# A change to a kernel

A Trainium2 kernel in raw Bass. Each change is traced through the code before it is run; then its result is given, and at the end why.

## The inputs

From the reference program:

~~~python
D_MODEL = 1024
BATCH = 1
SEQ = 256
DEPTH = 2
N_META = 16
BLK = 128
PAD = BLK - N_META
ROPE_THETA = 10000.0
EPS = 1e-6
NEG = -1e30
FOX_HEADS = 8
FOX_DH = 64
MLA_HEADS = 8
MLA_NOPE = 64
MLA_ROPE = 32
MLA_V = 64
MLA_QLORA = 384
MLA_KVLORA = 256
SWA_HEADS = 8
SWA_KV_HEADS = 2
SWA_DH = 64
WINDOW = 128
BRANCH_W = 512
N_BRANCH = 3
SPLIT_SIZES = (
    FOX_HEADS * FOX_DH, FOX_HEADS * FOX_DH, FOX_HEADS * FOX_DH, FOX_HEADS, BRANCH_W,
    MLA_QLORA, MLA_KVLORA, MLA_ROPE, BRANCH_W,
    SWA_HEADS * SWA_DH, SWA_KV_HEADS * SWA_DH, SWA_KV_HEADS * SWA_DH, BRANCH_W,
    N_BRANCH * D_MODEL,
)
N_IN = sum(SPLIT_SIZES)
MIX_W = D_MODEL // 4
N_BRANCH_2 = 4
CHUNK = 64
ROPE_BASE = 10000.0
CONV_K = 4
RET_HEADS = 4
RET_DK = MIX_W // RET_HEADS
RET_DV = MIX_W // RET_HEADS
SSD_HEADS = 4
SSD_P = MIX_W // SSD_HEADS
SSD_N = 128
SSD_GROUPS = 2
SSD_CONV_CH = MIX_W + 2 * SSD_GROUPS * SSD_N
GLA_HEADS = 4
GLA_DK = MIX_W // (2 * GLA_HEADS)
GLA_DV = MIX_W // GLA_HEADS
def setup_inputs(seed=0):
    out = dict(first_inputs(seed))
    for name, value in second_inputs(seed + 1).items():
        if name != "x":
            out[name + "_2"] = value
    return out
def setup_inputs(seed=0):
    import zlib
    import numpy as np
    out = dict(_drawn_inputs(seed))
    spreads = {}
    factors = {'norm_g': 3.106,
     'g_cq': 8.0,
     'g_ckv': 6.299,
     'sinks': 5.607,
     'ret_norm_g_2': 20.437,
     'ssd_conv_b_2': 3.099,
     'ssd_norm_g_2': 11.948,
     'gla_b_alpha_2': 3.5,
     'gla_norm_g_2': 21.0,
     'ml_conv_b_2': 7.532,
     'ml_b_i_2': 64.0,
     'ml_norm_g_2': 22.315,
     'final_norm_g_2': 7.742,
     'ffn_norm_g_2': 6.651}
    for name, (base, spread) in spreads.items():
        noise = np.random.default_rng([zlib.crc32(name.encode()), seed]).standard_normal(out[name].shape)
        drawn = base * np.exp(spread * noise) if base else spread * noise
        out[name] = jnp.asarray(drawn.astype(out[name].dtype))
    for name, factor in factors.items():
        out[name] = (out[name] * factor).astype(out[name].dtype)
    return out
~~~

## The kernel

This version passes the check below. Parts that the changes do not touch are left out, as marked.

~~~python
from contextlib import ExitStack
import numpy as np
import concourse.bass as bass
from concourse import mybir
F32 = mybir.dt.float32
F32R = mybir.dt.float32r
U32 = mybir.dt.uint32
ALU = mybir.AluOpType
ACT = mybir.ActivationFunctionType
AX = mybir.AxisListType
P = 128
D = 1024
KT = D // P
DEPTH = 2
META = 16
SEQ = 256
TA = META + SEQ
EPS = 1e-6
NEG = -1e30
THETA = 10000.0
SLOT = 2080
NSLOT = 4
# ... lines 23 to 28 stand in the diff
EXPERTS = 8
NF = FF // P
CAP = 104
PASSES = -(-SEQ // CAP)
W2B = 384
# ... lines 34 to 38 left out
def constants():
# ... lines 40 to 44 left out
        at = sum(x.shape[1] for x in parts)
# ... lines 46 to 58 left out
    put("ident", np.eye(P, dtype=f))
# ... lines 60 to 69 left out
    for name, window in (("causal", TA), ("band", P)):
        m = np.zeros((P, 0), f)
        for q0, nq in TT:
            rel = (q0 + i)[:, None] - np.arange(q0 + nq)[None, :]
# ... lines 74 to 91 left out
def build(nc, a, consts, out, events):
    ccols, _, c_shared, c_first = constants()
    with ExitStack() as ctx:
# ... lines 95 to 102 left out
        at_tail = -(-(at_ring + first_block + sum(n for _, n in ccols.values()) - c_first + 620) // 8) * 8
# ... lines 104 to 119 left out
        def carve(*shape):
            n = int(np.prod(shape))
            top[0] += n
            first = top[0] - n
            assert top[0] <= limit and (first >= n_low or top[0] <= n_low), (first, n, limit)
            if first < n_low:
                return shaped(mem_low[:, first:top[0]], shape)
            return shaped(mem_high[:, first - n_low:top[0] - n_low], shape)
# ... lines 128 to 136 left out
        def high_places(*shape):
            _, v = carve_both(*shape)
            return v.bitcast(F32), v
        wring, wring_r = zip(*[carve_both(SLOT) for _ in range(NSLOT)])
        hring, hring_r = zip(*[high_places(SLOT) for _ in range(NHIGH)])
# ... lines 142 to 154 left out
        tsc = carve(4, TA)
# ... lines 156 to 158 left out
        def const(name, parts=P):
            at, n = ccols[name]
            if at < c_shared:
                return cs[0:parts, at:at + n]
            if at < c_first:
                return cs1[0:parts, at - c_shared:at - c_shared + n]
            return cs2[0:parts, at - c_first:at - c_first + n]
# ... lines 166 to 172 left out
        vf, vm, vw = carve(3, 512), carve(3, 512), carve(3, P)
        cqkv = gates[:, 0:5, :]
        raw1 = gates_r[:, 16:24, :].bitcast(F32), gates_r[:, 16:24, :], zs_r[:, 0:8, :]
        low_rank = gates_r[:, 5:10, :].bitcast(F32), gates_r[:, 5:10, :], gates_r[:, 10:15, :]
        top[0] = at_sq
        sm = [carve(432) for _ in range(2)]
        ptm = [carve(W2B) for _ in range(2)]
        ptx = [carve(TA) for _ in range(2)]
        assert top[0] <= at_sq + KT * TA
        late = asc.rearrange("p a b -> p (a b)")
        ptm += [late[:, W2B * i:W2B * (i + 1)] for i in range(2)]
        ptx += [late[:, 2 * W2B:2 * W2B + TA], tsc[:, 0, :]]
        top[0] = mark
        T = SEQ
        c_all = sum(n for _, n in ccols.values())
        gates2, gates2_r = carve_both(32, T)
        raw2 = gates2_r[:, 16:24, :].bitcast(F32), gates2_r[:, 16:24, :], gates2_r[:, 24:32, :]
        turned = gates2[:, 0:2, :]
# ... lines 191 to 206 left out
        aw = [carve(W2B) for _ in range(2)]
        seg = [carve(W2B) for _ in range(2)]
        agla = carve(4, W2B)
# ... lines 210 to 215 left out
        lx = [carve(T) for _ in range(2)]
        lq = [carve(T) for _ in range(2)]
        lk = [carve(T) for _ in range(2)]
        o2 = sq[:, :, 0:T]
        ytok = sq.rearrange("p a b -> p (a b)")[:, 0:2 * D].rearrange("p (t d) -> p t d", t=2)
        x2, h2 = x[:, :, META:TA], h[:, :, 0:T]
# ... lines 222 to 235 left out
        raw, raw_r = map(list, zip(*[carve_both(2048) for _ in range(6)]))
        top[0] = mark
        hi_f, hi_r = zip(*[high_places(2048) for _ in range(HI)])
        for _ in range(1):
# ... lines 240 to 244 left out
        for _ in range(1):
# ... lines 246 to 249 left out
        he_f, he_h = zip(*[high_places(KT, CAP) for _ in range(2)])
        he_l = [high_places(KT, CAP)[1] for _ in range(2)]
# ... lines 252 to 255 left out
        pall_f, pall_r = zip(*[high_places(2, CAP) for _ in range(2)])
# ... lines 257 to 267 left out
        banks = [ctx.enter_context(nc.psum_tensor(f"bank{i}", [P, 512], F32)) for i in range(8)]
        ACC = banks[0:2]
        SB = banks[2:4]
        TB = banks[4:6]
        XB = banks[6]
        OB = banks[7]
# ... lines 274 to 280 left out
        def sig(name, *key, by=1):
            s = family(name)
            counts[name] += by
            new[(name, *key)] = counts[name]
            value_of[0] = s, counts[name]
            return s, by
        def at(name, *key):
            return family(name), events.get((name, *key), 1)
# ... lines 289 to 324 left out
        def pput(name, n):
            pcol[name] = sum(k for _, k in pcol.values()), n
# ... lines 327 to 391 left out
        rope_no = {name: i for i, (name, _) in enumerate(R)}
# ... lines 393 to 397 left out
        def scores2(pe, l, i):
# ... lines 399 to 409 left out
            if m:
                row = (rowa, None, rowm)[m - 1]
                for c, i0 in ((0, 0), (256, P)):
                    ins = pe.matmul(TB[g % 2][:, c:c + T - i0], const("sel", 4)[:, hd * P:(hd + 1) * P],
                                    row[0:4, i0:T], start=True, stop=True)
            ins.then_inc(*sig("s2_full", g))
        def pv2(pe, l, i):
# ... lines 417 to 426 left out
            for bank, lhs in ((OB, lambda t: vtok[:, m, t, 64 * hd:64 * hd + 64]), (XB, lambda t: const("ones")[:, 0:64])):
                if bank is OB or m == 3:
                    for t, c, i0 in ((0, 0, 0), (1, 256, P)):
                        ins = pe.matmul(bank[o0:o0 + 64, i0:T], lhs(t), w[:, c:c + T - i0],
                                        start=(t == 0), stop=(t == 1), skip_group_check=True)
            if hd % 2:
                if m == 3:
                    ins = pe.matmul(XB[:, 256:512], const("selpair", 4)[:, (hd // 2) * P:(hd // 2 + 1) * P],
                                    rowe[0:4, :], start=True, stop=True, skip_group_check=True)
                ins.then_inc(*sig("o2_full", g // 2))
        def levels2(pe, l, n):
# ... lines 438 to 442 left out
            for t in range(2 if n < 8 else 1):
                for hd in range(4):
                    k_, q_ = lk[n % 2][32 * hd:32 * hd + 32, :], lq[n % 2][32 * hd:32 * hd + 32, :]
                    q0 = t * P if n < 8 else P
                    ins = pe.matmul((*SB, *TB)[hd][:, t * P:(t + 1) * P], k_[:, t * P:(t + 1) * P], q_[:, q0:q0 + P],
                                    start=True, stop=True)
            ins.then_inc(*sig("level_full", l, n))
        YB = [*SB, *TB]
        UB = [(XB, OB), (ACC[0], ACC[1])]
        STEPS = [(2 * c, 2) for c in range(10)] + [(20, 1), (21, 1)]
        def up_parts(F, m):
            c, (f0, nf) = next((c, s_) for c, s_ in enumerate(STEPS) if s_[0] <= F < s_[0] + s_[1])
            raw = mring[c % 3][:, 2048 * m:2048 * m + KT * nf * P].rearrange("p (k c) -> p k c", k=KT)
            rest = (v[:, KT * P * m:KT * P * (m + 1)].rearrange("p (k c) -> p k c", k=KT)
                    for v in (*(r_[(splits_before_ffn[0] + F) % NHIGH] for r_ in (hring, hring_r)),
                              wring_r[(chunks_before_ffn[0] + F) % NSLOT]))
            return c, raw[:, :, (F - f0) * P:(F - f0 + 1) * P], *rest
        def mlp(pe, l, total):
# ... lines 461 to 471 left out
            for c, (f0, nf) in enumerate(STEPS):
                for f in range(nf):
                    F = f0 + f
# ... lines 475 to 489 left out
                    for m, k, i in order:
                        if F == 0 and (m, k, i) == (0, 0, 1):
                            total(TB[1], ("ffn", l), sq[:, 0, :], T)
                        _, _, _, high, low = up_parts(F, m)
# ... lines 494 to 502 left out
                if c:
                    down(c - 1)
# ... lines 505 to 524 stand in the diff
            kind, hd = g % 24 // 8, g % 8
            for i in (g, g + 1):
                pe.wait_ge(*at("pt_act", i))
                pe.wait_ge(*at("pt_dve", i))
# ... lines 529 to 538 stand in the diff
        def rope_tile(name):
            return 2 * (name[0] == "rk") + name[2]
        def first_row(l):
            return META if l == DEPTH - 1 else 0
# ... lines 543 to 561 left out
        def moe_pe(pe, gemm, open_group):
# ... lines 563 to 573 left out
            for t in range(2):
                ins = pe.matmul(XB[:, t:t + 1], sq[:, 0, t * P:(t + 1) * P], const("ones")[:, 0:1], start=True, stop=True)
            ins.then_inc(*sig("token_sums", 0))
            for t in range(2):
                for c in range(2):
                    for k in range(4):
                        ins = pe.transpose(YB[2 * t + c][:, k * P:(k + 1) * P], gained(4 * c + k)[:, t * P:(t + 1) * P],
                                           const("ident"))
# ... lines 582 to 585 left out
            gemm(("place", 1), [(const("ones"), sel0), (tri, sel1)], lambda b: b[:, 0:8])
            gemm(("total",), [(const("ones"), sel0), (const("ones"), sel1)], lambda b: b[:, 0:8])
            pe.wait_ge(*evacuated("total"))
            def gather(p, e):
                pe.wait_ge(family("m_pall"), p * EXPERTS + e + 1)
                for j in range(2):
                    for t in range(2):
                        for part in (htok_h, htok_l):
                            ins = pe.matmul((XB, OB)[j][0:CAP, :], pall_r[e % 2][:, t, :], part[:, t, 512 * j:512 * j + 512],
                                            start=(t == 0 and part is htok_h), stop=(t == 1 and part is htok_l))
                    ins.then_inc(family("m_picked"), 1)
            def spread(p, e):
                pe.wait_ge(family("m_picked_out"), p * 2 * EXPERTS + 2 * e + 2)
                for j in range(2):
                    for k in range(4):
                        ins = pe.transpose((XB, OB)[j][:, k * CAP:(k + 1) * CAP],
                                           picked[0:CAP, (4 * j + k) * P:(4 * j + k + 1) * P], const("ident", CAP)[:, 0:CAP])
                    if j:
                        for t in range(2):
                            ins = pe.matmul(OB[0:CAP, 4 * CAP:4 * CAP + 1], pall_f[e % 2][:, t, :],
                                            route[:, 5, 8 * t + e:8 * t + e + 1], start=(t == 0), stop=(t == 1))
                    ins.then_inc(family("m_gathered"), 1)
            def slot_turn(p, e):
                pe.wait_ge(family("m_he"), p * 2 * EXPERTS + min(2 * e + 4, 2 * EXPERTS))
                for t in range(2):
                    ins = pe.transpose(XB[0:CAP, t * P:(t + 1) * P], pall_f[e % 2][:, t, :], const("ident"))
                ins.then_inc(family("m_gt_full"), 1)
            def up(p, g):
# ... lines 614 to 618 left out
                for half in range(2):
                    n = up_tile(g, half)
                    pe.wait_ge(family("m_split"), p * TILES + n + 1)
                    for k in range(4):
                        kk = 4 * half + k
                        for i, (h_, w_) in enumerate(((he_h, hi_r[n % HI]), (he_h, raw_r[n % RAW]), (he_l, hi_r[n % HI]))):
# ... lines 625 to 627 left out
            def turn(p, g):
                pe.wait_ge(family("m_hidden"), p * UPS + g + 1)
                for f in range(2):
                    ins = pe.transpose(TB[g % 2][:, f * CAP:(f + 1) * CAP], act_e[0:CAP, g % 2, f * P:(f + 1) * P],
                                       const("ident", CAP)[:, 0:CAP])
                ins.then_inc(family("m_turned"), 1)
            def down(p, d):
# ... lines 635 to 640 left out
                for f in range(2):
                    for half in range(2):
                        at_ = f * D + 512 * half
                        for i, (a_, w_) in enumerate(((act_h, hi_r[n % HI]), (act_h, raw_r[n % RAW]), (act_l, hi_r[n % HI]))):
# ... lines 645 to 648 left out
            def scatter(p, e, r):
# ... lines 650 to 654 left out
                for j in range(2):
                    for part in (ye_h, ye_l):
                        ins = pe.matmul((XB, OB)[r % 2][:, j * T:(j + 1) * T], part[0:CAP, (2 * r + j) * P:(2 * r + j + 1) * P],
# ... lines 658 to 693 left out
        def moe_act(act):
            A, cp = nc.scalar.activation, nc.scalar.copy
            act.wait_ge(*at("token_sums", 0))
            A(token_root, XB[:, 0:2], ACT.Sqrt, bias=eps[:, 0:1], scale=1.0 / D).then_inc(*sig("token_root", 0))
# ... lines 698 to 705 left out
            def high(p, n):
                act.wait_ge(family(f"m_raw{n % RAW}"), p * (16 * TILES // RAW) + 16 * (n // RAW + 1))
                act.wait_ge(*tile_done(p, n - HI))
                cp(hi_r[n % HI], raw[n % RAW]).then_inc(family("m_high"), 1)
# ... lines 710 to 713 left out
            def picked_out(p, e):
                for j in range(2):
                    act.wait_ge(family("m_picked"), p * 2 * EXPERTS + 2 * e + j + 1)
                    cp(picked[0:CAP, 512 * j:512 * j + 512], (XB, OB)[j][0:CAP, :]).then_inc(family("m_picked_out"), 1)
# ... lines 718 to 722 left out
            def y_high(p, e):
                act.wait_ge(*tile_done(p, down_tile(HALF * e + HALF - 1)))
                for j in range(2):
                    cp(ye_h[0:CAP, 512 * j:512 * j + 512], SB[j][0:CAP, :]).then_inc(family("m_y_high"), 1)
            def body(p):
                for s in range(UPS + 2):
# ... lines 729 to 744 left out
                    if c == 0 and e:
                        act.wait_ge(family("m_gt_full"), p * EXPERTS + e)
                        cp(gt_r[0:CAP, :], XB[0:CAP, 0:T]).then_inc(family("m_gt"), 1)
# ... lines 748 to 751 left out
                    if s >= 2:
                        act.wait_ge(family("m_turned"), p * UPS + s - 1)
                        cp(act_h[:, s % 2, :], TB[s % 2][:, 0:2 * CAP]).then_inc(family("m_act_high"), 1)
# ... lines 755 to 758 left out
        def moe_dve(dve, st):
# ... lines 760 to 840 left out
            def add(p, e, r):
                dve.wait_ge(family("m_scattered"), p * 4 * EXPERTS + 4 * e + r + 1)
                v = x2[:, 2 * r:2 * r + 2, :]
                TTn(v, (XB, OB)[r % 2][:, :].rearrange("p (j c) -> p j c", j=2), v, ALU.add).then_inc(family("m_added"), 1)
            def body(p):
                place(p, 0)
                for s in range(UPS + 2):
# ... lines 848 to 867 left out
                    if s >= 2:
                        dve.wait_ge(family("m_act_high"), p * UPS + s - 1)
                        TTn(act_l[:, s % 2, :], TB[s % 2][:, 0:2 * CAP], act_f[:, s % 2, :], ALU.subtract)\
# ... lines 871 to 890 left out
        def _(pe):
# ... lines 892 to 897 left out
            def gemm(name, mms, out, chunk=None):
                bank = open_group(name)
                for i, (lhsT, rhs) in enumerate(mms):
                    ins = pe.matmul(out(bank), lhsT, rhs, start=(i == 0), stop=(i == len(mms) - 1))
# ... lines 902 to 904 left out
            def chunk(pieces):
# ... lines 906 to 908 left out
                return n, [wring[n % NSLOT][:, o:o + k * c].rearrange("p (k c) -> p k c", k=k) for o, k, c, _ in pieces]
# ... lines 910 to 912 left out
            def split_pieces(src, kt, c, cuts):
                n, first = len(chunks), len(tiles)
                chunks.append([(0, kt, c, src.rearrange("(k p) c -> p k c", p=P))])
                splits.append((n, kt, c, first))
                tiles.extend((len(splits) - 1, c0, c1) for c0, c1 in zip(cuts, cuts[1:]))
                high, low = hring_r[(len(splits) - 1) % NHIGH], wring_r[n % NSLOT]
                return n, first, *(v[:, 0:kt * c].rearrange("p (k c) -> p k c", k=kt) for v in (high, low))
            seen = [-1]
            def gemm3(name, ch, c0, m, operands, out, slots=tuple(range(KT)), key=None, src=(hh, hl)):
# ... lines 922 to 926 left out
                bank = open_group(name)
                kinds = ((high, src[0], "h_high"), (high, src[1], "h_ready"), (low, src[0], None))
                kt = range(len(slots))
                order = [(k, i) for k in kt for i in range(3)]
                if key is not None:
                    order = [(k, i) for k in kt for i in (0, 2)] + [(k, 1) for k in kt]
                for k, i in order:
# ... lines 934 to 937 left out
                    ins = pe.matmul(out(bank), lhsT, rhs, start=((k, i) == order[0]), stop=((k, i) == order[-1]))
# ... lines 939 to 945 left out
            def gemm3_two(names, ch, cols, m, lo, n, key, src=(hh, hl), between=None):
# ... lines 947 to 953 left out
                for part in ((0, 1), (2,)):
                    if part == (2,) and between:
                        between()
                    for name, bank, c0 in zip(names, two, cols):
                        for k in range(KT):
                            for i in part:
# ... lines 960 to 962 left out
                                ins = pe.matmul(bank[0:m, lo:n], w_[:, k, c0:c0 + m], h_[:, k, lo:n],
# ... lines 964 to 973 left out
            def total(bank, key, acc, n):
                pe.wait_ge(*at("squares_added", key, bank is OB))
                pe.matmul(bank[:, 0:n], const("ones"), acc[:, 0:n], start=True, stop=True)\
                    .then_inc(*sig("sum_full", bank is OB, key))
            def feat3(name, ch, c0, m, n, lo=0, **kw):
                gemm3(name, ch, c0, m, lambda w_, h_: (w_, h_[:, lo:n]), lambda b: b[0:m, lo:n], **kw)
            def tok3(name, ch, c0, m, t0, nt, **kw):
                gemm3(name, ch, c0, m, lambda w_, h_: (h_[:, t0:t0 + nt], w_), lambda b: b[0:nt, 0:m], **kw)
# ... lines 982 to 984 left out
            for j in range(KT):
                bank = open_group(("xt", j))
                for t, (t0, nt) in enumerate(TT):
                    ins = pe.transpose(bank[:, t0:t0 + nt], xs[0:nt, t * D + j * P:t * D + (j + 1) * P],
                                       const("ident", nt)[:, 0:nt])
                ins.then_inc(*sig(f"acc_full{j % 2}", "xt", j))
            def rope2(name):
                pe.wait_ge(*evacuated(*name))
                gemm(("rot", *name), [(const("rot64"), asc[:, rope_tile(name), 0:T])], lambda b: b[:, 0:T])
            for l in range(DEPTH):
                win, m0 = a["w_in"], first_row(l)
                ch = split_chunk(win, l, 2056, 2312)
                gemm3_two((("cq", l, 0), ("cq", l, 1)), ch, (0, P), P, m0, TA, ("raw", l), raw1[1:],
                          (lambda: total(XB, ("raw", l), sq[:, 0, :], TA)) if l else None)
                ch = split_chunk(win, l, 2312, 2568)
                feat3(("cq", l, 2), ch, 0, P, TA, lo=m0, src=raw1[1:])
                if l == 0:
                    pe.wait_ge(*at("tables_rest"))
                    total(XB, ("raw", l), sq[:, 0, :], TA)
# ... lines 1004 to 1007 left out
                for nm, lo in (("fq", 0), ("fk", 512)):
# ... lines 1009 to 1013 left out
                    if nm == "fq":
                        ch = split_chunk(win, l, 1536, 1672)
                        feat3(("ff", l), ch, 0, 8, TA)
# ... lines 1017 to 1023 stand in the diff
                    feat3(("z", l, 1 + j), ch, j * P, P, TA, lo=m0)
                ch = split_chunk(win, l, 1928, 2056)
                feat3(("z", l, 3), ch, 0, P, TA, lo=m0)
                for j in range(4):
# ... lines 1028 to 1030 left out
                    if j == 1:
# ... lines 1032 to 1034 left out
                        gemm(("krr", l), [(const("rot32", 32)[:, 0:32], asc[0:32, 3, :])], lambda b: b[0:32, 0:TA])
                        pe.wait_ge(*evacuated("cq", l, 4))
                        least = [eps[:, i:i + 1].broadcast_to((P, P)) for i in (2, 3)]
                        gemm(("sscq", l), [(const("ones"), qw[:, k, m0:]) for k in range(3)] + [(least[0], sq[:, 0, m0:])],
                             lambda b: b[:, m0:TA])
                        gemm(("ssckv", l), [(const("ones"), qw[:, k, :]) for k in (3, 4)] + [(least[1], sq[:, 0, :])],
                             lambda b: b[:, 0:TA])
                def rope_group(name, m, mat, lo=m0):
                    pe.wait_ge(*evacuated(*name))
                    gemm(("rot", *name), [(const(mat, m), asc[0:m, rope_no[name] % 2, lo:])], lambda b: b[0:m, lo:TA])
# ... lines 1045 to 1047 left out
                    feat3(("wq", l, j), ch, j % 2 * P, P, TA, lo=m0)
                    if j:
                        rope_group(("wq", l, j - 1), P, "rot64")
# ... lines 1051 to 1057 stand in the diff
                    if j % 2 == 0:
                        ch = split_chunk(win, l, 4008 + j * P, 4008 + (j + 2) * P)
                    feat3(("z", l, 8 + j), ch, j % 2 * P, P, TA, lo=m0)
# ... lines 1061 to 1067 left out
                    if j < 2:
                        rope_group(("mr", l, j), P, "rot32")
                ch = split_pieces(a["w_ukv"][l], 2, 1024, (0, 256, 512, 1024))
# ... lines 1071 to 1077 stand in the diff
                pe.wait_ge(*at("rope_done", len(ropes(l)) * (l + 1) - 1))
                pe.wait_ge(*at("kr_spread", l))
                pe.wait_ge(*at("c_moved", l))
                for i in range(24):
# ... lines 1082 to 1088 left out
                    for t0, nt in TT[m0 > 0:]:
                        ins = pe.matmul(SB[g % 2][0:nt, c:c + t0 + nt], q[0:K, hd, t0:t0 + nt],
                                        kk[0:K, kh, 0:t0 + nt], start=True, stop=True)
                        c += t0 + nt
# ... lines 1093 to 1121 left out
            for l in range(DEPTH):
                def totals():
                    total(XB, ("mix", l), tsc[:, 0, :] if l == 0 else sq[:, 0, :], T)
                    if l == 0:
                        total(OB, ("mix", l), sq[:, 0, :], T)
# ... lines 1127 to 1172 left out
                def gate_units(n):
                    for _ in range(n):
# ... lines 1175 to 1182 left out
                bank = open_group(("rt", l))
                for t in range(2):
                    ins = pe.transpose(bank[:, 68 * t:68 * t + 68], rows[0:68, t * P:(t + 1) * P], const("ident", 68)[:, 0:68])
                ins.then_inc(*sig(f"acc_full{unit['rt', l] % 2}", "rt", l))
                pe.wait_ge(*at("conv_ready", l, 1))
                for t in range(2):
                    bank = open_group(("sxt", l, t))
                    for j in range(2):
                        ins = pe.transpose(bank[:, j * P:(j + 1) * P], conv[:, j, t * P:(t + 1) * P], const("ident"))
# ... lines 1192 to 1210 left out
                for k, (mat, feature_tiles) in enumerate(NORMS):
                    gemm(("ssm", l, k), [(const(mat), squ[:, t, :]) for t in feature_tiles], lambda b: b[:, 0:T])
# ... lines 1213 to 1247 left out
        def _(sp):
# ... lines 1249 to 1267 left out
            sp.dma_start(xs[0:META, 0:D], a["meta_tokens"]).then_inc(*sig("x_loaded", 0, by=16))
# ... lines 1269 to 1304 left out
        def _(pool):
# ... lines 1306 to 1324 left out
            pool.wait_ge(*at("pt_act", 24 * DEPTH - 1))
# ... lines 1326 to 1340 left out
        def _(act):
            A, cp = nc.scalar.activation, nc.scalar.copy
            st = Steps(act, "act_own")
            for i, (dst, src) in enumerate(param_dmas[:n1]):
                act.dma_start(dst, src, allow_slow_non_contiguous=True).then_inc(*sig("params" if i else "norm_gains", i, by=16))
            act.dma_start(cs1, consts[:, c_shared:c_first]).then_inc(*sig("tables1", by=16))
            high_no = [0]
            def freed_by(i):
                s_, _, _ = tiles[i]
                if s_ < NHIGH:
                    return -1
                (_, *form, first), (_, *form_old, old), after = splits[s_], splits[s_ - NHIGH], splits[s_ - NHIGH + 1][3]
                return min(old + i - first, after - 1) if form_old == form else after - 1
            def high_parts(until, done=None):
                while high_no[0] < until and (done is None or freed_by(high_no[0]) <= done):
# ... lines 1356 to 1358 left out
                    n, kt, c, first = splits[s_]
# ... lines 1360 to 1363 left out
                    raw, high = (v[:, 0:kt * c].rearrange("p (k c) -> p k c", k=kt)[:, :, c0:c1]
                                 for v in (wring[n % NSLOT], hring_r[s_ % NHIGH]))
                    cp(high, raw).then_inc(*sig("w_high", i))
# ... lines 1367 to 1376 left out
            def high_tile(key, k, src, slot, n, lo=0):
                st.settle()
                cp(hh[:, slot, lo:n], src[:, lo:n]).then_inc(*sig("h_high", key, k))
# ... lines 1380 to 1386 left out
            def root_of_sum(bank, key, slot, n, least=0):
                act.wait_ge(*at("sum_full", bank is OB, key))
                st(A(rstd[:, slot, 0:n], bank[:, 0:n], ACT.Sqrt, bias=eps[:, least:least + 1], scale=1.0 / D),
# ... lines 1390 to 1393 left out
            for l in range(DEPTH):
# ... lines 1395 to 1408 left out
                def high_some(tiles):
                    for k in tiles:
                        act.wait_ge(*at("h_raw", l, k))
                        cp(hh[:, k, :], h[:, k, :]).then_inc(*sig("h_high", l, k))
                if l:
                    root_of_sum(XB, ("raw", l), 0, TA)
                for j in range(5):
                    b = full(act, "cq", l, j)
                    lo = m0 if j < 3 else 0
                    st(cp(cqkv[:, j, lo:], b[:, lo:TA]))
                    st(A(qw[:, j, lo:], b[:, lo:TA], ACT.Square), free("cq", l, j))
                    ahead("cq", l, j)
                    if l == 0 and j == 2:
                        root_of_sum(XB, ("raw", l), 0, TA)
# ... lines 1423 to 1429 left out
                for nm, dst, lo in (("fq", qf, m0), ("fk", kf, 0)):
                    for j in range(4):
                        b = full(act, nm, l, j)
                        st(cp(dst[0:64, 2 * j, lo:], b[0:64, lo:TA]))
                        st(cp(dst[0:64, 2 * j + 1, lo:], b[64:128, lo:TA]), free(nm, l, j))
# ... lines 1435 to 1438 left out
                    if nm == "fq":
                        act.wait_ge(*evacuated("ff", l))
                        st(A(asc[0:8, 0, :], tsc[0:8, 3, :], ACT.Abs))
                        z_tile(0)
# ... lines 1443 to 1449 stand in the diff
                for j in range(1, 4):
                    z_tile(j)
                z_tile(4)
# ... lines 1453 to 1457 left out
                for i in range(5):
                    name = "low_rank", l, i // 3 * 3
                    act.wait_ge(*at("h_raw", name, i % 3))
                    st(cp(low_rank[1][:, i, :], cqkv[:, i, :]), sig("h_high", name, i % 3))
                def rope_raw(name, m, lo=m0):
# ... lines 1463 to 1468 left out
                    st.settle()
                    st(cp(asc[0:m, r % 2, lo:], b[0:m, lo:TA]), free(*name))
                    ahead(*name)
# ... lines 1472 to 1478 stand in the diff
                for j in range(8, 12):
                    z_tile(j)
                for j in range(2):
                    rope_raw(("mr", l, j), P)
                for nm, dst, lo in (("mq", qm, m0), ("mk", km, 0)):
                    for j in range(4):
                        b = full(act, nm, l, j)
# ... lines 1486 to 1498 stand in the diff
                    sc = (64 ** -0.5, 96 ** -0.5, 64 ** -0.5)[kind]
                    s_ = stat[:, g % 2, :]
                    act.wait_ge(*at("neg_max", g))
# ... lines 1502 to 1504 left out
                    for t, (t0, nt) in list(enumerate(TT))[m0 > 0:]:
                        n = t0 + nt
                        st(A(sm[g % 2][0:nt, c:c + n], sm[g % 2][0:nt, c:c + n], ACT.Exp, scale=sc,
                             bias=s_[0:nt, 3 + t:4 + t], accum_out=s_[0:nt, 6 + t:7 + t]),
# ... lines 1509 to 1515 left out
                def high_branch(n):
                    act.wait_ge(*at("y_ready", 12 * l + 4 * n + 3))
                    for k, slot in enumerate(branch_slots(n)):
# ... lines 1519 to 1550 left out
            def copy_unit(dst, name, part, scale=1.0):
                b = full(act, *name)
                st(A(dst, b[part, 0:dst.shape[-1]], ACT.Copy, scale=scale), free(*name))
                ahead(*name)
            for l in range(DEPTH):
# ... lines 1556 to 1558 left out
                if l == 0:
                    root_of_sum(XB, ("mix", l), 0, T, 1)
                    root_of_sum(OB, ("mix", l), 1, T)
                def high_some(tiles):
                    for k in tiles:
                        act.wait_ge(*at("h_raw", ("mix", l), k))
                        cp(hh[:, k, 0:T], h[:, k, 0:T]).then_inc(*sig("h_high", ("mix", l), k))
                for j, name in enumerate((nm, l, i) for nm in ("rq", "rk") for i in range(2)):
                    copy_unit(asc[:, rope_tile(name), 0:T], name, slice(0, P))
                    if j == 2:
                        if l:
                            root_of_sum(XB, ("mix", l), 0, T)
# ... lines 1571 to 1597 left out
                def gate_tanh(n):
                    for _ in range(n):
# ... lines 1600 to 1606 left out
                for src, dst, n in ((tsc[0:36, 0, 0:T], 0, 36), (lg, 1, P)):
                    st(A(asc[0:n, dst, 0:T], src, ACT.Abs))
                    st.settle()
                    st(A(asc[0:n, dst, 0:T], asc[0:n, dst, 0:T], ACT.Exp, scale=-1.0))
                st(A(stat[0:4, 1, 15:16], pc(f"a_log{l}", parts=4), ACT.Exp))
                st.settle()
                for dst, n in ((0, 36), (1, P)):
                    st(A(asc[0:n, dst, 0:T], asc[0:n, dst, 0:T], ACT.Ln, bias=1.0), sig("ln2", l, dst))
# ... lines 1615 to 1646 left out
                def up_high(F, m):
# ... lines 1648 to 1654 left out
                    c, raw, _, high, _ = up_parts(F, m)
                    act.wait_ge(*at(f"mlp_w13_{c % 3}", c))
                    st(cp(high, raw), sig("up_high", F, m))
# ... lines 1658 to 1684 left out
                if l == 0:
                    up_high(1, 0)
                    up_high(1, 1)
                    root_of_sum(TB[1], ("ffn", l), 0, T)
                    st.settle()
                    st(cp(hh[:, :, 0:T], raw3[0]), sig("raw_moved", 0))
                    act.wait_ge(*at("h_ready", ("ffn", l), KT - 1))
                    st(cp(hl[:, :, 0:T], raw3_lf), sig("raw_moved", 1))
# ... lines 1693 to 1706 left out
            st(A(token_root, XB[:, 0:2], ACT.Sqrt, bias=eps[:, 0:1], scale=1.0 / D), sig("token_root", 1))
# ... lines 1708 to 1710 left out
                st(A(ytok[:, 0, 512 * c:512 * c + 512], YB[c][:, :], ACT.Identity, scale=token_scale[:, 0:1]),
                   sig("act_scaled", c))
        @block.vector
# ... lines 1714 to 1719 stand in the diff
                dve.wait_ge(*at("h_high", key, k))
                st(V.scalar_tensor_tensor(out=raw[2][:, k, 0:n], in0=src[:, k, 0:n], scalar=pc(gain, k),
                                          in1=raw[0][:, k, 0:n], op0=ALU.mult, op1=ALU.subtract), sig("h_ready", key, k))
# ... lines 1723 to 1745 left out
            def normalise(root, slot, gcol, src, dst, tiles, done, n=TA, d0=0, lo=0, then=None):
# ... lines 1747 to 1750 left out
                for i, k in enumerate(tiles):
                    st(V.scalar_tensor_tensor(out=dst[:, k, lo:n - d0], in0=src[:, k, d0 + lo:n], scalar=pc(gcol, i),
# ... lines 1753 to 1764 left out
            def low_until(until):
                while low_no[0] < until:
# ... lines 1767 to 1769 left out
                    n, kt, c, _ = splits[s_]
                    dve.wait_ge(*at("w_high", i))
                    raw, high, low = (v[:, 0:kt * c].rearrange("p (k c) -> p k c", k=kt)[:, :, c0:c1]
# ... lines 1773 to 1779 left out
            def low_up(F, m):
                dve.wait_ge(*at("up_high", F, m))
                _, raw, high, _, low = up_parts(F, m)
# ... lines 1783 to 1793 left out
            for l in range(DEPTH):
# ... lines 1795 to 1833 left out
                st(V.tensor_tensor_scan(tsc[0:8, 2, :], const("ones", 8)[:, 0:1].broadcast_to((8, TA)),
# ... lines 1835 to 1843 left out
                def rope(name, m, cos, sin, mat_src, outs, done, c0=m0):
# ... lines 1845 to 1849 left out
                    for i, (dst, lo, hi) in enumerate(outs):
                        st(V.tensor_tensor(dst[:, c0:], tsc[lo:hi, 0, c0:], tsc[lo:hi, 1, c0:], ALU.add),
# ... lines 1852 to 1854 left out
                rope(("krr", l), 32, const("cos32", 32), const("sin32", 32), asc[0:32, 3, :],
# ... lines 1856 to 1867 left out
                for j in range(4):
                    r = rope_no["wq", l, j]
                    low_after("wq", l, j)
                    rope(("rot", "wq", l, j), P, const("cos64"), const("sin64"), asc[:, r % 2, :],
# ... lines 1872 to 1875 left out
                rope(("rot", "wk", l), P, const("cos64"), const("sin64"), asc[:, r % 2, :],
# ... lines 1877 to 1881 left out
                for j in range(4):
                    low_after("mq", l, j)
                    if j < 2:
                        r = rope_no["mr", l, j]
                        rope(("rot", "mr", l, j), P, const("cos32"), const("sin32"), asc[:, r % 2, :],
                             [(qm[64:96, 4 * j + i, :], 32 * i, 32 * i + 32) for i in range(4)],
                             lambda: sig("rope_done", r))
                for j in range(4):
                    low_after("mk", l, j)
# ... lines 1891 to 1902 stand in the diff
                    sc = (64 ** -0.5, 96 ** -0.5, 64 ** -0.5)[kind]
                    s_ = stat[:, g % 2, :]
                    mask = const("band" if kind == 2 else "causal")
# ... lines 1906 to 1911 left out
                    for t, (t0, nt) in list(enumerate(TT))[m0 > 0:]:
                        n = t0 + nt
                        st(V.tensor_tensor_reduce(out=sm[g % 2][0:nt, c:c + n], in0=SB[g % 2][0:nt, c:c + n],
                                                  in1=mask[0:nt, c:c + n], scale=1.0, scalar=-3e38, op0=ALU.add,
                                                  op1=ALU.max, accum_out=s_[0:nt, t:t + 1]),
# ... lines 1917 to 1934 left out
                    for t, (t0, nt) in list(enumerate(TT))[m0 > 0:]:
                        n = t0 + nt
                        st(V.tensor_scalar(sm[g % 2][0:nt, c:c + n], sm[g % 2][0:nt, c:c + n],
                                           s_[0:nt, 9 + t:10 + t], None, ALU.mult),
# ... lines 1939 to 1943 left out
                def low_branch(n):
                    for k, slot in enumerate(branch_slots(n)):
# ... lines 1946 to 1952 left out
                for n in range(3):
                    for j in range(KT):
# ... lines 1955 to 1958 left out
                        dst = sq[:, j, m0:] if n == 0 else tsc[:, j % 4, m0:]
                        st(V.scalar_tensor_tensor(out=dst, in0=gates[:, n * 8 + j, m0:], scalar=1.0, in1=b[:, m0:TA],
                                                  op0=ALU.add, op1=ALU.mult), free("br", l, n, j))
                        if n:
                            st.settle()
                            st(V.tensor_tensor(sq[:, j, m0:], sq[:, j, m0:], dst, ALU.add),
# ... lines 1965 to 2005 left out
            def rope2(name, dst):
# ... lines 2007 to 2011 left out
                st(TTn(dst, tsc[:, 2, 0:T], tsc[:, 3, 0:T], ALU.add), sig("rope_done", rope_no[name]))
# ... lines 2013 to 2029 left out
            def scan(dst, src, op, n0, n1_):
                st(V.tensor_tensor_scan(dst, const("ones")[n0:n1_, 0:1].broadcast_to((n1_ - n0, T)), src, 0.0,
                                        ALU.mult, op))
            def pair_done(l, pair):
                m, p = ORDER2[pair // 2], pair % 2
                dve.wait_ge(*at("o2_full", 8 * l + pair))
                dst = o2[:, 2 * m + p, :]
                done = lambda: sig("o2_read", 8 * l + pair)
                if m in (0, 2):
                    st(V.tensor_copy(dst, OB[:, 0:T]), done())
                elif m == 1:
                    st(S3(out=tsc[:, 2, 0:T], in0=conv[:, p, :], scalar=pc(f"d{l}", p), in1=OB[:, 0:T], op0=ALU.mult,
                          op1=ALU.add))
                    st.settle()
                    st(S3(out=dst, in0=tsc[:, 2, 0:T], scalar=0.5, in1=zs2[:, 2 + p, :], op0=ALU.mult, op1=ALU.mult),
                       done())
                else:
                    st(TS(tsc[:, 2, 0:T], XB[:, 0:T], -1.0, None, ALU.mult))
                    st.settle()
                    st(TTn(tsc[:, 2, 0:T], tsc[:, 2, 0:T], XB[:, 0:T], ALU.max))
                    st.settle()
                    st(TTn(tsc[:, 2, 0:T], tsc[:, 2, 0:T], XB[:, 256:512], ALU.max))
# ... lines 2052 to 2055 left out
            for l in range(DEPTH):
# ... lines 2057 to 2233 left out
                for m, (nm, k0) in enumerate((("ret", 0), ("ssd", 2), ("gla", 3), ("ml", 5))):
                    for p in range(2):
                        j = 2 * m + p
                        k = 2 if m == 1 else k0 + p
                        dst = zs2[:, j, :] if m == 1 else tsc[:, j % 4, 0:T]
# ... lines 2239 to 2251 left out
                for n in range(4):
                    for j in range(KT):
# ... lines 2254 to 2257 left out
                        dst = sq[:, j, 0:T] if n == 0 else tsc[:, j % 4, 0:T]
# ... lines 2259 to 2345 left out
    for _ in range(2):
# ... lines 2347 to 2353 left out
~~~

## The check

Each version is built for the chip and then run in the instruction-level simulator with its race detector on. The run must end, and the outputs must be finite and agree with the reference within bounds. A version can fail by a data race, a semaphore race, a deadlock, NaN or inf, wrong values, a read of memory that it has not written, or a refusal by the build. The simulator fills memory that was never written with NaN and refuses most reads of bytes that still belong to an earlier tile.

## Change 1, to the kernel above

~~~diff
--- before.py
+++ after.py
@@ -23,6 +23,7 @@
 NHIGH = 2
 AHEAD = NHIGH * 2
 TT = [(0, META), (META, P), (META + P, P)]
+KEYS = [(0, P), (P, P), (2 * P, META)]
 HEADS = 8
 LV = [64, 32, 16, 8, 4, 2, 1]
 FF = 2816
@@ -505,20 +506,21 @@
             down(11)
         def transposes(pe, g):
             pe.wait_ge(*at("p_ready", g))
-            if g >= 1:
-                pe.wait_ge(*at("pt_dve", g - 1))
             if g >= 2:
+                pe.wait_ge(*at("pt_dve", g - 2))
                 pe.wait_ge(*at("pt_act", g - 2))
             c = first_row(g // 24)
-            p = sm[g % 2]
-            for qt, (q0, nq) in enumerate(TT):
+            p, bank, side = sm[g % 2], TB[g % 2], XB[0:META, 2 * P * (g % 2):2 * P * (g % 2 + 1)]
+            for q0, nq in TT:
                 if not q0 and c:
                     continue
-                for kt in range(qt + 1):
-                    k0, nk = TT[kt]
-                    dst = (XB[0:nk, q0:q0 + nq], TB[g % 2][0:nk, q0 - META:q0 - META + nq],
-                           TB[g % 2][0:nk, 256:384])[kt]
-                    ins = pe.transpose(dst, p[0:nq, c + k0:c + k0 + nk], const("ident", nq)[:, 0:nq])
+                ins = pe.transpose(bank[0:min(P, q0 + nq), q0:q0 + nq], p[0:nq, c:c + min(P, q0 + nq)],
+                                   const("ident", nq)[:, 0:nq])
+                if q0 == META:
+                    ins = pe.transpose(side[:, 0:P], p[:, c + P:c + P + META], const("ident"))
+                if q0 > META:
+                    ins = pe.transpose(bank[:, TA:TA + P], p[:, c + P:c + 2 * P], const("ident"))
+                    ins = pe.transpose(side[:, P:2 * P], p[:, c + 2 * P:c + TA], const("ident"))
                 c += q0 + nq
             ins.then_inc(*sig("pt_full", g))
         def pv_pair(pe, g):
@@ -529,10 +531,10 @@
             if g >= 2:
                 pe.wait_ge(*at("y_ready", g // 2 - 1))
             lo = first_row(g // 24)
-            for t, nk, q0 in ((0, META, lo), (1, P, META), (2, P, META + P)):
+            for t, nk, q0 in ((0, P, lo), (1, P, P - META), (2, META, 2 * P - META)):
                 for i in range(2):
                     v, v0 = ((vf, 64 * (hd + i)), (vm, 64 * (hd + i)), (vw, 64 * (hd // 4)))[kind]
-                    rhs = (ptx[(g + i) % 4][0:META, lo:], ptm[(g + i) % 4][:, 0:256], ptm[(g + i) % 4][:, 256:384])[t]
+                    rhs = (ptx[(g + i) % 4][:, lo:], ptm[(g + i) % 4][:, 0:160], ptm[(g + i) % 4][0:META, 160:192])[t]
                     ins = pe.matmul(OB[64 * i:64 * i + 64, q0:TA], v[0:nk, t, v0:v0 + 64], rhs,
                                     start=(t == 0), stop=(t == 2), skip_group_check=True)
             ins.then_inc(*sig("o_full", g // 2))
@@ -1017,7 +1019,7 @@
                         feat3(("z", l, 0), ch, 8, P, TA, lo=m0)
                 for c in range(2):
                     ch = split_chunk(win, l, 1024 + 256 * c, 1280 + 256 * c)
-                    for t, (t0, nt) in enumerate(TT):
+                    for t, (t0, nt) in enumerate(KEYS):
                         tok3(("fv", l, t, c), ch, 0, 256, t0, nt)
                 ch = split_chunk(win, l, 1672, 1928)
                 for j in range(2):
@@ -1051,7 +1053,7 @@
                 ch = split_chunk(win, l, 3752, 4008)
                 feat3(("wk", l), ch, 0, P, TA)
                 rope_group(("wq", l, 3), P, "rot64")
-                for t, (t0, nt) in enumerate(TT):
+                for t, (t0, nt) in enumerate(KEYS):
                     tok3(("wv", l, t), ch, P, P, t0, nt)
                 rope_group(("wk", l), P, "rot64", 0)
                 for j in range(4):
@@ -1071,7 +1073,7 @@
                 for j in range(4):
                     feat3(("mk", l, j), ch, j * P, P, TA, slots=(3, 4), key=None if j else ("low_rank", l, 3),
                           src=low_rank[1:])
-                for t, (t0, nt) in enumerate(TT):
+                for t, (t0, nt) in enumerate(KEYS):
                     gemm3(("mv", l, t), ch, 512, 512, lambda w_, h_: (h_[:, t0:t0 + nt], w_), lambda b: b[0:nt, 0:512],
                           slots=(3, 4), src=low_rank[1:])
                 pe.wait_ge(*evacuated("mv", l, 2))
@@ -1443,7 +1445,7 @@
                         st.settle()
                         st(A(asc[0:8, 1, :], asc[0:8, 0, :], ACT.Exp, scale=-1.0))
                 for c in range(2):
-                    for t, (t0, nt) in enumerate(TT):
+                    for t, (t0, nt) in enumerate(KEYS):
                         b = full(act, "fv", l, t, c)
                         st(cp(vf[0:nt, t, 256 * c:256 * c + 256], b[0:nt, 0:256]), free("fv", l, t, c))
                     ahead("fv", l, 2, c)
@@ -1472,7 +1474,7 @@
                 for j in range(4):
                     rope_raw(("wq", l, j), P)
                 rope_raw(("wk", l), P, 0)
-                for t, (t0, nt) in enumerate(TT):
+                for t, (t0, nt) in enumerate(KEYS):
                     b = full(act, "wv", l, t)
                     st(cp(vw[0:nt, t, :], b[0:nt, 0:P]), free("wv", l, t))
                 ahead("wv", l, 2)
@@ -1486,13 +1488,13 @@
                         st(cp(dst[0:64, 2 * j, lo:], b[0:64, lo:TA]))
                         st(cp(dst[0:64, 2 * j + 1, lo:], b[64:128, lo:TA]), free(nm, l, j))
                         ahead(nm, l, j)
-                for t, (t0, nt) in enumerate(TT):
+                for t, (t0, nt) in enumerate(KEYS):
                     b = full(act, "mv", l, t)
                     st(cp(vm[0:nt, t, :], b[0:nt, 0:512]), free("mv", l, t))
                 ahead("mv", l, 2)
                 def pt_copy(g):
                     act.wait_ge(*at("pt_full", g))
-                    st(cp(ptm[g % 4][:, :], TB[g % 2][:, 0:W2B]), sig("pt_act", g))
+                    st(cp(ptx[g % 4][:, m0:], TB[g % 2][:, m0:TA]), sig("pt_act", g))
                 for i in range(24):
                     g = 24 * l + i
                     kind, hd = i // 8, i % 8
@@ -1714,6 +1716,8 @@
         def _(dve):
             V = nc.vector
             st = Steps(dve, "dve_own")
+            for b in TB:
+                st(V.memset(b[0:P, 0:META], 0.0))
             dve.wait_ge(*at("memory_set"))
             fg, fw = (par1[:, pcol1[name][0]:pcol1[name][0] + 8] for name in ("final_g", "final_w"))
             def raw_low(key, raw, gain, src, k, n):
@@ -1891,12 +1895,17 @@
                 low_after("mv", l, 2)
                 def pt_copy(g):
                     dve.wait_ge(*at("pt_full", g))
-                    st(V.tensor_copy(ptx[g % 4][0:META, m0:], XB[0:META, m0:TA]), sig("pt_dve", g))
+                    st(V.tensor_copy(ptm[g % 4][:, 32:160], TB[g % 2][:, TA:TA + P]))
+                    side = XB[0:META, 2 * P * (g % 2):2 * P * (g % 2 + 1)].rearrange("p (a b) -> p a b", a=2)
+                    st(V.tensor_copy(ptm[g % 4][0:META, 0:320].rearrange("p (a b) -> p a b", a=2)[:, :, 0:32],
+                                     side[:, :, 96:P]), sig("pt_dve", g))
                 def gated(pair):
                     dve.wait_ge(*at("o_full", pair))
                     j = pair % 12
                     st(V.scalar_tensor_tensor(out=zs[:, j, m0:], in0=OB[:, m0:TA], scalar=0.5, in1=zs[:, j, m0:],
                                               op0=ALU.mult, op1=ALU.mult), sig("y_ready", pair))
+                for v in ptm:
+                    st(V.memset(v[:, 0:32], 0.0))
                 for i in range(24):
                     g = 24 * l + i
                     kind, hd = i // 8, i % 8
~~~

### Trace

1. The hunks, in order.
 - `KEYS` adds key tiles of 128, 128 and 16.
 - `transposes` drops the wait on `pt_dve` g-1 for g-2, and writes TB[g%2] columns 0:400 and half of XB rows 0:16.
 - `pv_pair` takes new `rhs` slices of ptx and ptm.
 - Three PE loops and three ACT loops (`fv`, `wv`, `mv`) move from TT to KEYS.
 - ACT `pt_copy` writes ptx from TB; DVE `pt_copy` writes ptm from TB and XB.
 - DVE gains a memset of TB[:, 0:16] and, per layer, of the ptm columns 0:32.

2. Value tiles. `tok3(("fv", l, t, c), ...)` yields b[0:nt], and ACT copies `vf[0:nt, t, ...]` under the same three names. Both sides have nt = 128, 128, 16. vf, vm and vw are carved with three slots. Group counts, `free` and `ahead` names stay. The keys cover 0..271 once each. This closes.

3. Transposed geometry, layer 0 (c = 0).
 - Query tile 0: `bank[0:16, 0:16]` from p[0:16, 0:16], then c = 16.
 - Query tile 1: bank[0:128, 16:144] from p[:, 16:144], side[:, 0:128] from p[:, 144:160]; c = 160.
 - Query tile 2: bank[:, 144:272] from p[:, 160:288], bank[:, 272:400] from p[:, 288:416], side[:, 128:256] from p[:, 416:432].
 The sm width is 432, so the last read ends exactly there. In layer 1, c starts at 16 and tile 0 is skipped, giving the same columns. The bank limit of 512 holds, and the two XB halves are 0:256 and 256:512.

4. Do the copies place the right queries? `ptm[:, 32:160]` takes TB 272:400, that is keys 128..255 for queries 144..271. The strided copy puts side[:, 96:128] (queries 112..143, keys 128..143) at ptm columns 0:32, and side[:, 224:256] (queries 240..271, keys 256..271) at 160:192. `pv_pair` uses q0 = 112 with 160 columns, and q0 = 240 with 32 columns; both end at 272. The first matmul has q0 = lo and ptx[:, lo:]. Queries 16..111 against keys 128..143 are dropped, and those are masked. The values agree.

5. Which bytes are read without a transpose having written them? ptx column 0:16, rows 16:128, comes from TB rows that tile 0 never writes. `V.memset(b[0:P, 0:META], 0.0)` writes them first, and every layer 0 transpose writes only rows 0:16 there. The start flag clears bits and not data, as the Trainium skill's PSUM page states, so the zeros last. Layer 1 reads from column m0 = 16, after which the later uses of TB do not matter. Printed lines show no use of TB before layer 0 attention. The memset is fp32 on VectorE, which may write PSUM.

6. ptm columns 0:32, rows 16:128, need zeros too. `for v in ptm: st(V.memset(v[:, 0:32], 0.0))` runs per layer, and the per-head copies touch only rows 0:16 there. ptm[2] and ptm[3] lie in `late`, that is asc. ACT's raw rope writes to asc end before DVE's last rope, which reads them and waits for the PE rotation; the memset follows on DVE. ptm[0:2] lie in sq, at 864..1632 of 2176. The printed readers of sq finish before that point through the same chain.

7. Swapped owners. ptx[3] is `tsc[:, 0, :]`, now written by ACT on all 128 partitions. DVE's rope scratch in tsc precedes `p_ready`, which precedes `pt_full`, which ACT waits for. Reuse of slot g%4: PE finishes matmuls in program order, so if the elided PE loop puts pair g-4's products ahead of transposes g, `pt_full` covers the reader, whichever engine copies. `pv_pair` waits for both `pt_act` and `pt_dve`. `pt_dve` rides on the second DVE copy; VectorE is a strict FIFO and the first copy goes to disjoint columns.

8. Does removing the wait on `pt_dve` g-1 let PE write XB while DVE reads it? For g = 1, PE writes XB columns 256:512 while head 0's copy reads columns 96:128 and 224:256. The bytes are disjoint; the bank and quadrant are not. Order remains if DVE's copy g-1 stands before `p_ready` of g on its queue, since transposes(g) waits for that. The placing is in left-out lines. The same-half slots of g and g-2 are guarded by the wait on `pt_dve` g-2.

9. Does TB collide? ACT reads TB[g%2][:, m0:272] and DVE reads TB[g%2][:, 272:400], both released by `pt_full` g, with no wait between them. The PSUM page says two engines reading one bank and quadrant together collide on the chip, reads included. The two accesses are disjoint reads, so they are no byte race; only a detector that models read-read bank collisions would object. Whether this check's simulator does so is not settled by the code. PE's next write to that bank, g+2, waits for both `pt_act` and `pt_dve`.

10. Operand legality. The strided copy has 16 partitions, two blocks of 32, equal on both sides; 2 × 160 = 320 fits in ptm's 384. Transpose identities are 16 or 128 square. No new space is carved, no new cyclic wait appears, and the removed wait only loosens the order.

11. Weighing. Values, initial zeros, buffer reuse and counts all close. The riskiest access is DVE's read of TB beside ACT's, followed by PE's write of the other half of XB. Bytes are kept apart by columns 272 and 256, and reuse is closed by the waits on `pt_dve` g-2 and `pt_act` g-2. A bank-level conflict report stays the main alternative; a pass is the likelier forecast.

Verdict before the run: it passes the check (chance of passing: 62 in 100).

### Result

The version failed with a data race.

~~~text
PsumBankConflict: PSUM bank conflict (core 0): Activation READ(bank4) and the earlier DVE READ(bank4) both use PSUM bank 4, partitions 0-31, and nothing orders them: the earlier instruction is DVE instruction #180 and engine Activation is only synchronized with DVE instructions through #179.
Prior Instruction I-24034 : DVE TensorCopy wait:S[pt_full]>=1 out=[dt.float32@mem_high_set+3072:[[36367, 128], [1, 128]]] in=[dt.float32@bank4_set+272:[[512, 128], [1, 128]]]  update:S[dve_own]++1
Current Instruction I-19145 : ACT TensorCopy wait:S[pt_full]>=1 out=[dt.float32@mem_high_set+3808:[[36367, 128], [1, 272]]] in=[dt.float32@bank4_set:[[512, 128], [1, 272]]]  update:S[pt_act]++1
~~~

## Trying a fix

Step 9 found this: bank 4 is TB[0], ACT reads columns 0:272, DVE #180 reads 272:400, and DVE #179 is ACT's horizon. One engine must read TB; ACT can, without a new cross-engine wait. Step 8's XB halves likewise share one bank, so `pt_dve` g-1 must gate PE.

~~~diff
--- before.py
+++ after.py
@@ -507,6 +507,7 @@
         def transposes(pe, g):
             pe.wait_ge(*at("p_ready", g))
+            if g >= 1:
+                pe.wait_ge(*at("pt_dve", g - 1))
             if g >= 2:
-                pe.wait_ge(*at("pt_dve", g - 2))
                 pe.wait_ge(*at("pt_act", g - 2))
             c = first_row(g // 24)
@@ -1495,4 +1496,5 @@
                 def pt_copy(g):
                     act.wait_ge(*at("pt_full", g))
+                    st(cp(ptm[g % 4][:, 32:160], TB[g % 2][:, TA:TA + P]))
                     st(cp(ptx[g % 4][:, m0:], TB[g % 2][:, m0:TA]), sig("pt_act", g))
                 for i in range(24):
@@ -1896,8 +1898,7 @@
                 def pt_copy(g):
                     dve.wait_ge(*at("pt_full", g))
-                    st(V.tensor_copy(ptm[g % 4][:, 32:160], TB[g % 2][:, TA:TA + P]))
-                    side = XB[0:META, 2 * P * (g % 2):2 * P * (g % 2 + 1)].rearrange("p (a b) -> p a b", a=2)
-                    st(V.tensor_copy(ptm[g % 4][0:META, 0:320].rearrange("p (a b) -> p a b", a=2)[:, :, 0:32],
-                                     side[:, :, 96:P]), sig("pt_dve", g))
+                    side = XB[0:META, 2 * P * (g % 2):2 * P * (g % 2 + 1)]
+                    st(V.tensor_copy(ptm[g % 4][0:META, 0:32], side[:, 96:P]))
+                    st(V.tensor_copy(ptm[g % 4][0:META, 160:192], side[:, P + 96:2 * P]), sig("pt_dve", g))
                 def gated(pair):
                     dve.wait_ge(*at("o_full", pair))
~~~

ACT alone now reads TB and DVE alone reads XB; `pt_act` follows both TB copies, and the restored wait keeps PE off XB until DVE has finished. The two engines write disjoint ptm columns, with the strided copy split into plain ranges. No new kind of wait can deadlock. The remaining risk is a hidden fault: left-out uses of TB before attention or the per-layer memset of ptm. A pass is likelier. Chance of passing: 73 in 100.

The patched version passed the check.

The check accepts the whole patch; the patched version was not run on a chip. Moving the copy cures the reported conflict. That `pt_dve` g-1 "must gate PE" is not shown: whether `p_ready` already orders it rests on left-out lines. The patch gives up the loosened wait. "One engine must read TB" is stricter than the rule: a wait that orders the two copies would also remove the conflict, and no run tried it. "ACT alone now reads TB and DVE alone reads XB" holds only for `pt_copy`: `root_of_sum(XB, ...)` reads XB on ACT.

## Why change 1 failed

By the message and the Trainium skill's PSUM page, two engines may not use one bank and 32-partition quadrant at once, whatever the columns, reads against reads included. Before the change ACT alone copied `TB` in `pt_copy` and DVE copied only `XB`; after it both copied `TB[g % 2]`, and both instructions in the message wait on `pt_full` with nothing that orders one after the other. A chip would be exposed too: the page measured ScalarE-read with VectorE-read raising PSUM_COLLISION, with mostly wrong data for the readers. This kernel on a chip: not run.

The trace in hindsight. Step 9 cited the page that counts such reads as collisions. It then called them "disjoint reads, so they are no byte race" and left the checker's rule open; the run reports the PSUM bank conflict as a data race. Step 9 states the missing wait and the chip's rule rightly; the error is in step 11, which names a bank conflict only as an alternative and forecasts a pass because columns keep the bytes apart.

Step 7 leaned on one signal, on the second of two DVE copies, to cover both; the first run stopped before it tested that point. The patched version keeps the pattern, with two copies on each engine and the signal on the second, and the simulator accepted it.

Step 8 raised a second suspicion: PE writing one half of `XB` while DVE reads the other. No run reported it.

To carry over. When a change lets two of TensorE, ScalarE and VectorE use the same PSUM bank and quadrant, look for an order between the two accesses; disjoint columns and read-only access do not remove the conflict.
